# A change to a kernel

A Trainium2 kernel in Tile. Each change is traced through the code before it is run; then its result is given, and at the end why.

## The inputs

From the reference program:

~~~python
D_MODEL = 1024
BATCH = 1
SEQ = 512
DEPTH = 1
CTX_LEN = 256
GRID_W = 64
N_HEADS = 16
N_KV_HEADS = 4
GROUP = N_HEADS // N_KV_HEADS
HEAD_DIM = D_MODEL // N_HEADS
ATTN_WIDTH = N_HEADS * HEAD_DIM
KV_WIDTH = N_KV_HEADS * HEAD_DIM
WINDOW = 128
Q_BLOCK = 128
ROPE_BASE = 10000.0
CONV_WIDTH = D_MODEL
CONV_SIZE = 3
N_EXPERTS = 16
EXPERT_FF = D_MODEL
CAPACITY_FACTOR = 2
N_MOD = 6
IN_WIDTH = ATTN_WIDTH + 2 * KV_WIDTH + 3 * CONV_WIDTH + 2 * D_MODEL
EPS = 1e-6
NEG_INF = -1e30
CHUNK = 64
EXPAND = 2
E_A = EXPAND * D_MODEL // 2
E_B = EXPAND * D_MODEL // 2
A_GROUPS = 8
A_BLOCK = 128
B_GROUPS = 8
CONV_WIDTH_2 = 31
PLE_DIM = 256
NORM_EPS = 1e-6
LN_EPS = 1e-5
N_IN = 3 * E_A + 3 * E_B + 2 * D_MODEL
SPLIT_IDX = [E_A, 2 * E_A, 3 * E_A, 3 * E_A + E_B, 3 * E_A + 2 * E_B,
             3 * E_A + 3 * E_B, 3 * E_A + 3 * E_B + D_MODEL]
_drawn_inputs = setup_inputs
def setup_inputs(seed=0):
    out = dict(first_inputs(seed))
    for name, value in second_inputs(seed + 1).items():
        if name != "x":
            out[name + "_2"] = value
    return out
def setup_inputs(seed=0):
    import zlib
    import numpy as np
    out = dict(_drawn_inputs(seed))
    spreads = {}
    factors = {'ctx': 4.488,
     'b_mod': 2.902,
     'norm1_g': 6.328,
     'attn_sink': 8.0,
     'norm2_g': 28.949,
     'final_norm_g': 2.942,
     'b_in_2': 5.691,
     'a_ln_g_2': 22.746,
     'a_ln_b_2': 56.334,
     'a_bs_2': 8.874,
     'b_conv_b_2': 8.0,
     'b_gn_g_2': 16.178,
     'b_gn_b_2': 43.548,
     'ple_norm_g_2': 38.319,
     'c_ctx': 2.89}
    for name, (base, spread) in spreads.items():
        noise = np.random.default_rng([zlib.crc32(name.encode()), seed]).standard_normal(out[name].shape)
        drawn = base * np.exp(spread * noise) if base else spread * noise
        out[name] = jnp.asarray(drawn.astype(out[name].dtype))
    for name, factor in factors.items():
        out[name] = (out[name] * factor).astype(out[name].dtype)
    return out
~~~

## The kernel

This version passes the check below. Parts that the changes do not touch are left out, as marked.

~~~python
from contextlib import ExitStack
import numpy as np
import concourse.bass as bass
import concourse.tile as tile
from concourse import mybir
from concourse._compat import with_exitstack
F32 = mybir.dt.float32
F32R = mybir.dt.float32r
BF16 = mybir.dt.bfloat16
AF = mybir.ActivationFunctionType
OP = mybir.AluOpType
PSUM = bass.MemoryType.PSUM
T, D, L, HD, NE, CAP = 512, 1024, 256, 64, 16, 64
KT = D // 128
NT = T // 128
NEG = -1e30
# ... lines 17 to 25 left out
def _constants():
# ... lines 27 to 42 left out
    nxt = np.where(k <= q, 0.0, NEG).astype(np.float32)
    z = np.zeros((128, 128), np.float32)
    z2 = np.zeros((128, 256), np.float32)
    c[:, CL["mask"]] = np.concatenate([z2, prev, z, nxt, z2], 1)
# ... lines 47 to 50 left out
def tile_two_blocks(ctx: ExitStack, tc: tile.TileContext, a, out):
    nc = tc.nc
    ACT, DVE, PE, POOL, SP = nc.scalar, nc.vector, nc.tensor, nc.gpsimd, nc.sync
    ctx.enter_context(tc.manual_schedule())
    cp = ctx.enter_context(tc.tile_pool(name="cp", bufs=1))
# ... lines 56 to 77 left out
    def bank(name="pb", shape=(512,), dt=F32):
        return cur["ps"].tile([128] + list(shape), dt, name=name, tag="b")
# ... lines 80 to 90 left out
    xb = [big(f"x{i}", [2, D]) for i in range(2)]
    cb = big("ctx", [2, D])
    SP.dma_start(out=xb[0], in_=x_d[:, 0:2])
    for i, n in enumerate(("c", "c_ctx")):
# ... lines 95 to 103 left out
    for gi, g in enumerate(groups):
# ... lines 105 to 111 left out
    cw_rows, _ = rows("b_conv_w_2")
# ... lines 113 to 115 left out
    for d_, v in loads[:2]:
        ACT.dma_start(out=d_, in_=v)
# ... lines 118 to 132 left out
    def brows(tag, name, off=0, n=D, q=None):
        t_ = gp.tile([128, n], F32, name=tag + name, tag=tag)
# ... lines 135 to 141 left out
    def power(dst):
        POOL.tensor_tensor(dst, dst, mhalf.to_broadcast(list(dst.shape)), op=OP.pow)
# ... lines 144 to 149 left out
        p_ = bank()
        for i in range(n):
            PE.matmul(p_, zer[:, 0:128], zer, start=(i == 0), stop=(i == n - 1))
    def halves(w, *kind):
        return [(w[512 * h:512 * h + 512], 512 * n) + (kind if n and h else ()) for n in range(2) for h in range(2)]
    class Weights:
        def __init__(self, specs, allocs=None):
            self.allocs = {} if allocs is None else allocs
            self.specs, self.raw, self.parts = specs, {}, {}
            self.nd = self.ns = 0
        def load(self, upto):
            while self.nd <= min(upto, len(self.specs) - 1):
                w, c0 = self.specs[self.nd][:2]
# ... lines 163 to 168 left out
        def begin(self):
            while True:
# ... lines 171 to 173 left out
                kind = (self.specs[i] + (None,))[2]
# ... lines 175 to 187 left out
        def steps(self, i, n=4, lo_engine=None):
            if i < self.ns or i >= len(self.specs):
                return []
            st = []
            def step(j, second):
                if not st:
                    st.extend(self.begin())
                raw, hi, lo = st
                k = raw.shape[1] // n
                ks = slice(k * j, k * j + k)
                if second:
                    (lo_engine or DVE).tensor_tensor(lo[:, ks], raw[:, ks], hi[:, ks].bitcast(F32), op=OP.subtract)
                else:
                    ACT.activation(hi[:, ks], raw[:, ks], AF.Copy)
            return [lambda j=j: step(j // 2, j % 2) for j in range(2 * n)]
        def split(self, upto):
            while self.ns <= min(upto, len(self.specs) - 1):
                for f in self.steps(self.ns):
                    f()
        def get(self, i):
            if i not in self.parts and self.specs[i][2:] == ("raw",):
# ... lines 209 to 229 left out
        PE.matmul(ps, ah, bh, start=first, stop=False)
        PE.matmul(ps, ah, bl, start=False, stop=False)
        PE.matmul(ps, al, bh, start=False, stop=last)
    def gemm_ct(ps, w, m, xs, nk=KT):
        wh, wl = w
        ms = slice(m * 128, m * 128 + 128)
        for k in range(nk):
            mm3(ps, wh[:, k, ms], wl[:, k, ms], xs.hi(k), xs.lo(k), k == 0, k == nk - 1)
            yield
    def gemm_tc(ps, w, t, xs, nk=KT):
        wh, wl = w
        ts = slice(t * 128, t * 128 + 128)
        for k in range(nk):
            mm3(ps, xs.hi(k, ts), xs.lo(k, ts), wh[:, k], wl[:, k], k == 0, k == nk - 1)
            if k % 2:
                yield
    def run(gen):
        for _ in gen:
            pass
    RATE = 1.8
    class Filler:
# ... lines 251 to 254 left out
        def defer(self, steps, fn):
            self.late.append([steps, fn])
# ... lines 257 to 271 left out
        def share(self, rate):
            self.acc += rate
# ... lines 274 to 281 left out
        def run(self, gen):
            for _ in gen:
                self.tick()
    F = Filler()
    p_ = bank()
# ... lines 287 to 293 left out
        p_ = bank()
# ... lines 295 to 297 left out
        p_ = bank("pb", (256,))
# ... lines 299 to 305 left out
    def mod_cols(n, mr):
        p_ = bank("pb", (256,))
# ... lines 308 to 310 left out
        DVE.tensor_add(modc[:, c:c + 2, :], p_[:, 0:4].rearrange("p (a b) -> p a b", b=2),
                       column("b_mod", c, 2)[:, :, None].to_broadcast([128, 2, 2]))
# ... lines 313 to 318 left out
    def unit(t0, between=lambda: None):
# ... lines 320 to 322 left out
        rstd(rs[:, t0:t0 + 2], ss[:, t0:t0 + 2], D, 1e-6)
# ... lines 324 to 329 left out
    specs = [(w_in, 1024), (w_in, 1280), (w_in, 0)]
    mods = [(w_mod[512 * h:512 * h + 512], c, "raw") for c in (3072, 3584, 4096, 4608, 2048, 2560, 5120, 5632)
            for h in range(2)]
    for g in range(4):
        if g < 3:
            specs.append((w_in, 256 * (g + 1)))
        for c in (1536, 3584, 2560):
            specs.append((w_in, c + 256 * g))
            if len(mods) > 8:
                specs.append(mods.pop(0))
    for j in range(4):
        for p_ in ((w_in, 4608 + 256 * j), (w_pa1, 256 * j), (w_in, 5632 + 256 * j), (w_pc1, 256 * j)):
            specs.append(p_)
            if j in (1, 2):
                specs.append(mods.pop(0))
    specs += [(w_o1[512 * h:512 * h + 512], 512 * n) for h in range(2) for n in range(2)]
    W = Weights(specs)
    ci = [0]
    def nextw():
        i = ci[0]
        ci[0] += 1
        return i, W.get(i)
    W.load(0)
# ... lines 353 to 355 left out
    W.load(1)
# ... lines 357 to 361 left out
        p_ = bank()
# ... lines 363 to 369 left out
        p_ = bank("pb", (2, 256))
# ... lines 371 to 378 left out
    def gain1(k0):
        ks = slice(k0, k0 + 2)
        DVE.tensor_scalar(ga1[:, ks], modc[:, 8 + k0:10 + k0, :], 1.0, None, op0=OP.add)
        DVE.tensor_mul(ga1[:, ks], ga1[:, ks], column("norm1_g", k0, 2)[:, :, None].to_broadcast([128, 2, 2]))
# ... lines 383 to 389 left out
        DVE.tensor_scalar(l, t_, sc, sh, op0=OP.mult, op1=OP.add)
# ... lines 391 to 393 left out
        for p_ in banks:
# ... lines 395 to 424 left out
    st = W.steps(0)
    st.pop(0)()
    st.pop(0)()
# ... lines 428 to 433 left out
    wk = W.parts[0]
    kacc = [bank("ka") for _ in range(2)] + [kvc[:, 0:512]]
# ... lines 436 to 439 left out
    for f in st:
# ... lines 441 to 453 left out
    st1 = W.steps(1)
    unit(4, lambda: [st1.pop(0)() for _ in range(4)])
    for d_, v in loads[2:]:
        POOL.dma_start(out=d_, in_=v)
    wv = W.parts[1]
    vacc = [bank("va") for _ in range(2)] + [kvc[:, 512:1024]]
# ... lines 460 to 486 left out
    nextw(), nextw()
# ... lines 488 to 490 left out
    def rope(ps, t0):
        r = sp.tile([128, 2, 4, 64], F32, name="rope", tag="rope", bufs=1)
        s = sp.tile([128, 2, 4, 64], F32, name="ropes", tag="ropes", bufs=1)
        pv = ps.rearrange("p t (h d) -> p t h d", d=64)
        cs = C("cos").rearrange("p (t d) -> p t d", d=64)[:, t0:t0 + 2, None, :].to_broadcast([128, 2, 4, 64])
        DVE.tensor_mul(r, pv, cs)
# ... lines 497 to 499 left out
        for j in range(2):
            for h in range(2):
                DVE.tensor_mul(s5[:, j, :, h], p5[:, j, :, h, ::-1, :],
                               sn[:, t0 + j, None, h].to_broadcast([128, 4, 2, 16]))
# ... lines 504 to 507 left out
    def k_post(part):
# ... lines 509 to 511 left out
        k8 = kr.rearrange("p t h d -> p (t h) d")[:, :, None, :].to_broadcast([128, 8, 2, 64])
# ... lines 513 to 530 left out
    W.split(2)
# ... lines 532 to 536 left out
    W.load(3)
    sink8 = cp.tile([128, 16], F32, name="sink8")
    DVE.tensor_scalar(sink8, sink, 8.0, None, op0=OP.mult)
# ... lines 540 to 544 left out
    def ahead(nxt, step):
        if nxt and step >= lead[0]:
            nxt.pop(0)()
    def q_group(g):
        i, w = nextw()
        nxt = W.steps(i + 1)
# ... lines 551 to 562 left out
        for tp in range(2):
            pq = bank("pq", (2, 256))
            for j in range(2):
                for s, _ in enumerate(gemm_tc(pq[:, j], w, 2 * tp + j, hx)):
                    ahead(nxt, 8 * tp + 4 * j + s)
                    yield
# ... lines 569 to 573 left out
    def ct_chunk(xs, post, hooks=None):
        i, w = nextw()
        nxt = W.steps(i + 1)
        hooks = hooks or {}
        for m in range(2):
            p_ = bank()
            for s, _ in enumerate(gemm_ct(p_, w, m, xs)):
                ahead(nxt, 8 * m + s)
                for h in hooks.get(8 * m + s, ()):
                    h()
                yield
            post(m, p_)
    WIDE = [(t, h) for h in range(2) for t in range(NT)]
    DEEP = [(0, 0), (1, 0), (0, 1), (1, 1), (2, 0), (2, 1), (3, 0), (3, 1)]
    def tc512(xs, post, order, hooks=None, cut=False, split=True):
        ws, ps = {}, {}
        hooks = hooks or {}
        nxt = []
        for u, (t, h) in enumerate(order):
            if h not in ws:
                i, ws[h] = nextw()
                assert not nxt
                nxt = W.steps(i + 1) if split or not h else []
            pieces = 2 if cut and t == NT - 1 else 1
            if t not in ps:
                ps[t] = [bank() for c in range(pieces)]
            ts = slice(t * 128, t * 128 + 128)
            for c in range(pieces):
                cs = slice(c * 256, c * 256 + 256) if pieces > 1 else slice(0, 512)
                p_ = ps[t][c][:, 0:cs.stop - cs.start]
                for kk in range(4):
                    k = 4 * h + kk
                    mm3(p_, xs.hi(k, ts), xs.lo(k, ts), ws[h][0][:, kk, cs], ws[h][1][:, kk, cs], k == 0,
                        k == KT - 1)
                    if not c:
                        if nxt and (order is WIDE or u > 0 or kk):
                            r = 2 if order is DEEP and 1 not in ws else 1
                            for f in nxt[:r]:
                                f()
                            nxt = nxt[r:]
                        for f in hooks.get(4 * u + kk, ()):
                            f()
                if h:
                    post(t, cs, p_)
    def mod_hooks(h, dst, add, after):
        w = []
        def step(k):
            if not w:
                w.append(nextw()[1])
# ... lines 623 to 632 left out
    for i, (n, o) in enumerate((("b_mod", 3072), ("b_mod", 4096), ("norm2_g", 0))):
        v_ = bass.AP(tensor=a[n].tensor, offset=a[n].offset + o, ap=[[2, 128], [256, 4], [1, 2]])
        POOL.dma_start(out=bmp[:, 8 * i:8 * i + 8].rearrange("p (q k) -> p q k", k=2), in_=v_)
    def mod_columns(c, acc_):
        p_ = bank("pb", (4,))
        for j in range(4):
            cs = slice(256 * (j // 2) + j % 2, 256 * (j // 2) + 256, 2)
            PE.matmul(p_[:, j:j + 1], acc_[:, cs], onec, start=True, stop=True)
# ... lines 641 to 663 left out
    class Block:
# ... lines 665 to 706 left out
        def values(self):
# ... lines 708 to 710 left out
            for kk in range(nk + 1):
# ... lines 712 to 718 left out
                yield
# ... lines 720 to 726 left out
    def order():
        n = 0
        for g in range(4):
            if g < 3:
                yield q_group(g + 1)
            for post in conv_posts(g):
# ... lines 733 to 737 left out
                yield ct_chunk(hx, post, hooks)
# ... lines 739 to 748 left out
    for n, new in enumerate(blocks):
# ... lines 750 to 761 left out
        for _ in vals:
# ... lines 763 to 768 left out
    gp = ctx.enter_context(tc.tile_pool(name="gp", bufs=1, reuse_waits="tile"))
# ... lines 770 to 773 left out
    cur["ps"] = pb.enter_context(tc.tile_pool(name="psB", bufs=8, space=PSUM, reuse_waits="tile"))
# ... lines 775 to 778 left out
    one = gp.tile([128, 128], F32, name="one")
    DVE.memset(one, 1.0)
    def gate_start(tag, off):
        g_ = gp.tile([128, D], F32, name=tag, tag=tag)
        DVE.memset(g_, 0.0)
        ACT.dma_start(out=g_[0:1], in_=bass.AP(tensor=a["b_mod"].tensor, offset=a["b_mod"].offset + off,
                                               ap=[[0, 1], [1, D]]))
        return g_
    def gate_row(dst):
        p_ = bank()
        PE.matmul(p_, one, dst, start=True, stop=True)
# ... lines 790 to 800 left out
    elist = [(wmats[w][e][256 * q:256 * q + 256], 2, D) for p in range(8) for w in range(3)[:2 if p == 7 else 3]
# ... lines 802 to 807 left out
    def eload(tags):
        for tag in tags.split():
            i = len(etiles)
            if i < len(elist) and not (tag == "wr" and i >= len(elist) - 14):
                w, k, nc_ = elist[i]
                if tag == "X":
                    t_ = [gp.tile([128, D], F32, name="ewa", tag="g1b"),
                          cp.tile([128, CL["cmask"].start - nc0], F32, name="ewb", tag="cst2")[:, 0:D]]
# ... lines 816 to 825 left out
    for j in range(4):
# ... lines 827 to 837 left out
        for q, (xs, post) in enumerate(((hx, gate), (os_, proj_a), (hx, gate), (ys_, proj_c))):
# ... lines 839 to 849 left out
    xr = [big(f"xr{i}", [2, D]) for i in range(2)]
    W.load(len(specs) - 2)
# ... lines 852 to 855 left out
    def half(n):
        return slice(n * 512, n * 512 + 512)
# ... lines 858 to 864 left out
    def router_prep():
        p_ = bank("pb", (16,))
        for k in range(KT):
            PE.matmul(p_, sh2[:, k:k + 1].to_broadcast([128, 128]), wr_[:, k], start=(k == 0), stop=(k == KT - 1))
        DVE.tensor_scalar(rb, p_, -1.0, None, op0=OP.mult)
        DVE.scalar_tensor_tensor(wr_, wr_, -1.0, ga2[:, :, None].to_broadcast([128, KT, 16]), op0=OP.mult, op1=OP.mult)
    aff = gp.tile([128, NT, 32], F32, name="aff")
    DVE.memset(aff, 0.0)
    DVE.tensor_copy(aff[:, :, 16], C("tok"))
    x1_d = dp.tile([T, D], F32, name="x1_d")
# ... lines 875 to 877 left out
    lg = gp.tile([128, NT, 16], F32, name="lg")
# ... lines 879 to 882 left out
    tri_ = cp.tile([128, 512], BF16, name="tri_", tag="sT")
    tri, ones = tri_[:, 0:128], tri_[:, 128:256]
    ge = tri_[:, 256:384].rearrange("p (t c) -> p t c", t=NT)
    DVE.tensor_scalar(tri, C("mask")[:, 256:384], 0.0, None, op0=OP.is_equal)
# ... lines 887 to 889 left out
    def post_x1(t, s_, pv):
        DVE.tensor_mul(pv, pv, g1b[:, s_])
        DVE.tensor_add(xrow(t, s_), pv, xrow(t, s_))
    xTs = {}
    def half_T(t, n):
        p_ = bank("pT", (4, 128))
# ... lines 896 to 899 left out
        for sq in (late, not late):
            if sq:
                ACT.activation(tops, xrow(t, half(n)), AF.Square, accum_out=sq1[:, t, n:n + 1])
            else:
                ACT.activation(xTs[t], p_, AF.Copy)
    def rms(t):
        DVE.tensor_add(s1(t), sq1[:, t, 0:1], sq1[:, t, 1:2])
        rstd(s1(t), s1(t), D, 1e-6)
# ... lines 908 to 921 left out
        DVE.scalar_tensor_tensor(l, l, s1(t), rb, op0=OP.mult, op1=OP.add)
# ... lines 923 to 929 left out
    pw_d = dp.tile([128, NT, D], F32, name="pw_d")
    pw = {}
    def pw_load():
        pw["p"] = big("pk", [2, NT * 256])
        pw["w"] = big("wpl", [2, D])
# ... lines 935 to 943 left out
    def pw_tile(i):
        t, n = i // 2, i % 2
        p_ = bank("pw")
        for k in range(2):
            PE.matmul(p_, pw["p"][:, 1, k * 512 + t * 128:k * 512 + t * 128 + 128], pw["w"][:, k, half(n)],
                      start=(k == 0), stop=(k == 1))
            yield
        if t == 3:
            o = tops if n else affT
            ACT.activation(o, p_, AF.Copy)
            POOL.dma_start(out=pw_d[:, t, half(n)], in_=o)
        else:
            o = pw["p"][:, 0] if t == 2 else xe[:, t].rearrange("p k c -> p (k c)")
            ACT.activation(o[:, half(n)], p_, AF.Copy)
            if n:
                POOL.dma_start(out=pw_d[:, t], in_=o)
        yield
    sums = {}
    def out_quarter(u, n, h, hooks):
        i, w = nextw()
        nxt = W.steps(i + 1) if u < 3 else []
        for t in range(NT):
# ... lines 966 to 968 left out
            for kk in range(4):
                k = 4 * h + kk
                mm3(sums[n, t], mg.hi(k, ts), mg.lo(k, ts), w[0][:, kk], w[1][:, kk], k == 0, k == KT - 1)
                for f in nxt[:2]:
                    f()
                nxt = nxt[2:]
                for f in hooks.get(16 * u + 4 * t + kk, ()):
                    f()
            if h:
                post_x1(t, half(n), sums[n, t])
# ... lines 979 to 1018 left out
        DVE.max(out=m8, in_=a0)
# ... lines 1020 to 1040 left out
    PE.transpose(rt[:, 0, 0:16], thr.to_broadcast([16, 128]), ident[:16, :16])
    th = rt[:, 0, None, 0:16].to_broadcast([128, NT, 16])
# ... lines 1043 to 1045 left out
    PE.matmul(cnt, tri, ge, start=True, stop=False)
    for t in range(NT - 1):
        PE.matmul(cnt[:, t + 1:], ones, ge[:, t, None, :].to_broadcast([128, NT - 1 - t, 32]), start=False, stop=False)
    for t in range(NT):
        PE.matmul(cnt[:, :, 16:32], ones, ge[:, t, None, 0:16].to_broadcast([128, NT, 16]), start=False,
                  stop=(t == NT - 1))
    DVE.tensor_tensor(pp, ge, cnt, op=OP.mult)
    post = gp.tile([128, NT, 32], F32, name="post", tag="post")
# ... lines 1054 to 1058 left out
    def onehot(p):
        Gu[p] = tmp("Gu", (NT, 128))
        DVE.tensor_tensor(Gu[p].rearrange("p t (e s) -> p t e s", e=2),
                          C("iota")[:, None, None, :].to_broadcast([128, NT, 2, 64]),
                          post[:, :, 2 * p:2 * p + 2, None].to_broadcast([128, NT, 2, 64]), op=OP.is_equal)
    onehot(0)
    Gs = tmp("Gs", (NT, 128))
    DVE.tensor_mul(Gs, Gu[0], aff[:, :, 17:18].to_broadcast([128, NT, 128]))
# ... lines 1067 to 1076 left out
    def gates(p):
        p_ = bank("pg", (18,))
        for t in range(NT):
            PE.matmul(p_, Gu[p][:, t], aff[:, t, 0:18], start=(t == 0), stop=(t == NT - 1))
        if p:
            DVE.tensor_copy(ix[:, p:p + 1], p_[:, 16:17])
            DVE.tensor_copy(sl[:, p:p + 1], p_[:, 17:18])
        for e in range(2):
            es = slice(64 * e, 64 * e + 64)
            DVE.tensor_copy(gt_[es, p:p + 1], p_[es, 2 * p + e:2 * p + e + 1])
        if p:
            r = xe[:, p % 2].rearrange("p k c -> p (k c)")
            POOL.indirect_dma_start(out=r, out_offset=None, in_=x1_d,
                                    in_offset=bass.IndirectOffsetOnAxis(ap=ix[:, p:p + 1], axis=0))
            ACT.activation(r, r, AF.Copy, scale=sl[:, p:p + 1])
    def slots(p, n):
        r = xe[:, p % 2].rearrange("p k c -> p (k c)")
        p_ = bank("pg", (4, 128))
        for i in range(4):
            PE.transpose(p_[:, i], r[:, dcol(4 * n + i)], ident)
        for i in range(4):
            k = 4 * n + i
            DVE.tensor_scalar(xe[:, p % 2, k], p_[:, i], ga2[:, k:k + 1], sh2[:, k:k + 1], op0=OP.mult, op1=OP.add)
    GT = []
    def slots_T(p):
        if not p:
            GT.append(big2("GT", [4, 512], F32R))
        p_ = bank("pg", (512,))
        for t in range(NT):
            PE.transpose(p_[:, t * 128:t * 128 + 128], Gu[p][:, t], ident)
        ACT.activation(GT[0][:, p % 4], p_, AF.Copy)
    def pair_gemm(ps, i0, lhs, side=()):
        for q in range(4):
            for f in side[q:q + 1]:
                f()
            tiles = [etiles[i0 + 2 * q + e][0] for e in range(2)]
            for kk in range(2):
                k = 2 * q + kk
                for n in range(2):
                    for e in range(2):
                        PE.matmul(ps[64 * e:64 * e + 64, n], lhs(k, e), tiles[e][kk][:, n * 512:n * 512 + 512],
                                  start=(k == 0), stop=(k == KT - 1), tile_position=(0, 64 * e))
            for i in range(i0 + 2 * q, i0 + 2 * q + 2):
                if i not in (5, 9, 19):
                    eload(etiles[i][1])
    ybuf = {}
    def combine_half(p, t, n):
        p_ = bank("pg")
        lhs = GT[0][:, p % 4, t * 128:t * 128 + 128]
        if p == 7 and n:
            PE.matmul(p_, lhs.bitcast(F32), ylast, start=True, stop=True)
        else:
            PE.matmul(p_, lhs, ybuf[p][:, 0, n * 512:n * 512 + 512], start=True, stop=False)
            PE.matmul(p_, lhs, ybuf[p][:, 1, n * 512:n * 512 + 512], start=False, stop=True)
        DVE.tensor_add(xrow(t, half(n)), p_, xrow(t, half(n)))
    def combine(p, ts):
        for t in ts:
            for n in range(2):
                combine_half(p, t, n)
    def put_y(p, py, ns=(0, 1)):
        yt = {}
        for n in ns:
            yt[n] = tmp("yt")
            DVE.scalar_tensor_tensor(yt[n], py[n] if type(py) is list else py[:, n], gt_[:, p:p + 1], g2b[:, half(n)], op0=OP.mult, op1=OP.mult)
            ACT.activation(ybuf[p][:, 0, half(n)], yt[n], AF.Copy)
        for n in ns:
            DVE.tensor_sub(ybuf[p][:, 1, half(n)], yt[n], ybuf[p][:, 0, half(n)].bitcast(F32))
    ae = cp.tile([128, NT, 2], F32, name="ae")
    sq4 = cp.tile([128, NT, 2, 2], F32, name="sq4")
    xf = []
    def xrow2(t, s=slice(None)):
        return xf[t // 2][:, t % 2, s]
    def x2_half(t, n, tile_):
        combine_half(7, t, n)
        DVE.tensor_mul(xrow2(t, half(n)), xrow(t, half(n)), fng[:, half(n)])
        for i, row in enumerate((xrow, xrow2)):
            ACT.activation(tile_("sqx"), row(t, half(n)), AF.Square, scale=D ** -0.5,
                           accum_out=sq4[:, t, n, i:i + 1])
    w2 = a["w_in_2"][0]
    U0, V0, ZA0, AB0, AG0, ZB0, GA0, GB0 = (i * D for i in range(8))
# ... lines 1157 to 1163 stand in the diff
        specs += [(w2, GA0 + 256 * j), (a["w_pa_2"][0], 256 * j)]
    specs += [(w2, GB0 + 256 * j) for j in range(4)]
    specs += [(w2, ZB0 + 256 * j) for j in range(4)]
    specs += [(a["w_pb_2"][0], 256 * j) for j in range(4)]
    specs += halves(a["w_out_2"][0], "mx") + halves(a["w_ple_gate_2"][0])
    W = Weights(specs, {"mx": lambda sh: (big3("wxh", sh, F32R), big("wxl", sh, F32R))})
    ci[0] = 0
    lead[0] = 1
    cmat = identr
    rsel = None
    for p in range(8):
        i0 = 24 * p
        def xlhs(k, e):
            return xe[:, p % 2, k, 64 * e:64 * e + 64]
        pa_ = bank3("pa_")
        side = []
        if p == 0:
            side = [lambda k=k: gather(*k) for k in ((0, 1, 2), (3, 4), (5, 6), (7,))]
        else:
            side = [lambda: None] + [lambda t=t: combine(p - 1, t) for t in ((0,), (1,), (2, 3))]
        pair_gemm(pa_, i0, xlhs, side)
        hb = big("hb", [2, D])
        for n in range(2):
            ACT.activation(hb[:, 0, n * 512:n * 512 + 512], pa_[:, n], AF.Silu)
        pu = bank3("pu")
        side = [lambda: gates(p + 1) if p < 7 else None, lambda: gates(0) if not p else None]
        pair_gemm(pu, i0 + 8, xlhs, side)
        for n in range(2):
            DVE.tensor_mul(hb[:, 0, n * 512:n * 512 + 512], pu[:, n], hb[:, 0, n * 512:n * 512 + 512])
        slots_T(p)
        for n in range(2):
            p_ = bank("pg", (4, 128))
            for i in range(4):
                PE.transpose(p_[:, i], hb[:, 0, dcol(4 * n + i)], ident)
            d_ = hb[:, 1, n * 512:n * 512 + 512].rearrange("p (a b) -> p a b", b=128)
            if n:
                DVE.tensor_copy(d_, p_)
            else:
                ACT.activation(d_, p_, AF.Copy)
        if p < 6:
            onehot(p + 2)
        side = []
        if p < 7:
            slots(p + 1, 0)
            side = [lambda: None, lambda: slots(p + 1, 1)]
        if p == 5:
            fng = gp.tile([128, D], F32, name="fng", tag="g1b")
            cst3 = cp.tile([128, CL["cmask"].start - nc0], F32, name="cst3", tag="cst2")
            ACT.dma_start(out=fng, in_=brow("final_norm_g", 0, D))
        py = bank3("py")
        def hlhs(k, e):
            return hb[:, 1, k * 128 + 64 * e:k * 128 + 64 * e + 64]
        if p < 7:
            pair_gemm(py, i0 + 16, hlhs, side)
            ybuf[p] = big("yb", [2, D], F32R)
            put_y(p, py)
            continue
        i0 += 16
        W.load(1)
        py = [py[:, 0], bank3("py1")[:, 0]]
        xf.extend(big(f"xf{i}", [2, D]) for i in range(2))
        strip = gp.tile([128, 128], F32R, name="strip", tag="post")
        rsel = strip[0:64, 96:104]
        DVE.tensor_scalar(strip, ident, 0.0, None, op0=OP.mult)
        for z in range(2):
            DVE.tensor_scalar(strip[:, 31 + 32 * z:32 + 32 * z], ident[:, 0:1], 0.0, 1.0 / 128, op0=OP.mult, op1=OP.add)
        DVE.tensor_add(rsel, ident[0:64, 0:8], ident[0:64, 32:40])
        DVE.tensor_scalar(cmat, ident, -1.0 / 128, None, op0=OP.add)
        ybuf[p] = big("yb", [2, D], F32R)
        for n in range(2):
            for q, (k0, nk) in enumerate(lasts[n]):
                if n and q == 2:
                    for t in range(2):
                        x2_half(t, 0, tmp)
                if n and q == 3:
                    for t in range(2, NT):
                        x2_half(t, 0, tmp)
                tiles = [etiles[i0 + e][0] for e in range(2)]
                i0 += 2
                for k in range(k0, k0 + nk):
                    for e in range(2):
                        PE.matmul(py[n][64 * e:64 * e + 64], hlhs(k, e), tiles[e][k - k0], start=(k == 0),
                                  stop=(k == KT - 1), tile_position=(0, 64 * e))
            if n:
                ylast = hb[:, 0, half(1)]
                DVE.scalar_tensor_tensor(ylast, py[1], gt_[:, p:p + 1], g2b[:, half(1)], op0=OP.mult, op1=OP.mult)
            else:
                put_y(p, py, [n])
    pc.close()
    pq2.close()
    cv = ctx.enter_context(tc.tile_pool(name="cv", bufs=9, reuse_waits="tile"))
    bp3 = ctx.enter_context(tc.tile_pool(name="bp3", bufs=4, reuse_waits="tile"))
    tq = ctx.enter_context(tc.tile_pool(name="tq", bufs=3, reuse_waits="tile"))
    cur["ps"] = ctx.enter_context(tc.tile_pool(name="psD", bufs=8, space=PSUM, reuse_waits="tile"))
    def big3(name, shape, dt=F32):
        return bp3.tile([128] + shape, dt, name=name, tag="B3")
    def tm(name="t", shape=(512,)):
        return tq.tile([128] + list(shape), F32, name=name, tag="t")
    bvb = cst3[:, 0:D]
# ... lines 1263 to 1282 stand in the diff
        DVE.scalar_tensor_tensor(ae[:, t, 0:1], sq4[:, t, 0, 0:1], 1e-6, sq4[:, t, 1, 0:1], op0=OP.add, op1=OP.add)
        DVE.tensor_add(ae[:, t, 1:2], sq4[:, t, 0, 1:2], sq4[:, t, 1, 1:2])
        DVE.scalar_tensor_tensor(ae[:, t, 1:2], ae[:, t, 0:1], 1e-6, ae[:, t, 1:2], op0=OP.mult, op1=OP.add)
        power(ae[:, t])
    def x2_diag(t):
        DVE.tensor_scalar(dg[:, t], ident, ae[:, t, 1:2], None, op0=OP.mult)
    def xf_row(t):
        ACT.activation(xrow2(t), xrow2(t), AF.Copy, scale=ae[:, t, 0:1])
    w0 = W.steps(0)
    def w0_do(n):
        for _ in range(n):
            w0.pop(0)()
    hT = {}
    def h2_T(t, k):
        if not t:
            hT[k] = bank("hT", (NT, 128))
        PE.matmul(hT[k][:, t], xrow2(t, slice(k * 128, k * 128 + 128)), dg[:, t], start=True, stop=True)
    def h2_put(k):
        p_ = hT.pop(k).rearrange("p a b -> p (a b)")
        g_ = column("norm_g_2", k)
        ACT.activation(h2.hi(k), p_, AF.Copy, scale=g_)
        DVE.scalar_tensor_tensor(h2.lo(k), p_, g_, h2.hi(k).bitcast(F32), op0=OP.mult, op1=OP.subtract)
    K0 = 6
    for t in range(NT):
        x2_half(t, 1, lambda name: jk)
        if t:
# ... lines 1309 to 1314 stand in the diff
            h2_T(t, k)
    x2_stats(NT - 1)
    x2_diag(NT - 2)
    for k in range(K0):
        h2_T(NT - 2, k)
    w0_do(2)
    x2_diag(NT - 1)
    for k in range(K0):
        h2_T(NT - 1, k)
        h2_put(k)
        if k in (1, 3):
            w0_do(2)
    def first_chunk(post):
        i, (wh, wl) = 0, W.parts[0]
        ci[0] = 1
        ps = [bank() for m in range(2)]
        nxt = W.steps(1)
        for k in range(KT):
            if k == 6:
                W.parts.pop(0)
            for z, (w_, x_) in enumerate(((wh, h2.hi), (wl, h2.hi), (wh, h2.lo))):
                for m in range(2):
                    PE.matmul(ps[m], w_[:, k, m * 128:m * 128 + 128], x_(k), start=(k == 0 and z == 0),
                              stop=(k == KT - 1 and z == 2))
            if k in (1, 2):
                for t in range(NT):
                    h2_T(t, k + 5)
                h2_put(k + 5)
            if k == 3:
                w0_do(2)
            if k > 3:
                for f in nxt[:2]:
                    f()
                nxt = nxt[2:]
        for m in range(2):
            post(m, ps[m])
    wsb = big3("wsb", [2, 8, 128])
    wsT = big3("wsT", [2, 8, 128])
    cmk = cst3[:, D + 192:D + 320]
    def spatial_load():
        POOL.dma_start(out=wsb[:, 0], in_=a["a_ws_2"][0].rearrange("g i j -> i g j"))
        POOL.dma_start(out=wsb[:, 1].rearrange("p a b -> p (a b)"), in_=brow("a_bs_2", 0, D))
        POOL.dma_start(out=cmk, in_=a["consts"][:, CL["cmask"]])
        POOL.dma_start(out=bvb, in_=brow("b_in_2", V0, D))
    def spatial_mask():
        DVE.tensor_mul(wsb[:, 0], wsb[:, 0], cmk[:, None, :].to_broadcast([128, 8, 128]))
    def spatial_T(n):
        p_ = bank("pT", (4, 128))
        for g in range(4):
            PE.transpose(p_[:, g], wsb[:, 0, 4 * n + g], ident)
        ACT.activation(wsT[:, 0, 4 * n:4 * n + 4], p_, AF.Copy)
    def spatial_bias(n):
        p2 = bank("pT", (4, 128))
        PE.matmul(p2, one, wsT[:, 0, 4 * n:4 * n + 4], start=True, stop=True)
        for g in range(4):
            DVE.scalar_tensor_tensor(wsT[:, 1, 4 * n + g], p2[:, g], column("a_ln_b_2", 4 * n + g),
                                     wsb[:, 1, 4 * n + g], op0=OP.mult, op1=OP.add)
    bhooks = {0: ({}, {}), 1: ({}, {1: [spatial_mask], 6: [lambda: spatial_T(0)], 9: [lambda: spatial_T(1)],
                                    11: [lambda: spatial_bias(0)], 14: [lambda: spatial_bias(1)]}),
              2: ({}, {4 * t: [lambda t=t: xf_row(t)] for t in range(NT)}), 3: ({}, {})}
    BG = []
    def bg(n):
        while n > 0 and BG:
            for f in BG.pop(0):
                if f:
# ... lines 1380 to 1391 stand in the diff
        ACT.activation(gsp[:, 0], src, AF.Copy)
        POOL.tensor_tensor(gsp[:, 1], src, gsp[:, 0].bitcast(F32), op=OP.subtract)
    def conv_tap(ct, k):
        def f():
            if k == 0:
                co[ct] = cv.tile([128, 512], F32, name="co", tag="cv")
                DVE.tensor_scalar(co[ct], cin[ct][:, 0:512], ctap(0, ct), column("b_conv_b_2", ct), op0=OP.mult,
                                  op1=OP.add)
            else:
                DVE.scalar_tensor_tensor(co[ct], cin[ct][:, k:k + 512], ctap(k, ct), co[ct], op0=OP.mult, op1=OP.add)
        return f
    def gn_center(ct):
        p_ = bank()
        for z in range(2):
            PE.matmul(p_, cmat, gsp[:, z], start=(z == 0), stop=(z == 1))
        sq = tm("sq")
        ACT.activation(sq, p_, AF.Square)
        ACT.activation(co[ct], p_, AF.Copy)
        sqs[ct] = sq
    sqs = {}
    def gn_var(ct):
        for z in range(2):
            PE.matmul(pvar[:64], strip[:, 31 - ct:95 - ct], gsp[:, z], start=(ct == 0 and z == 0),
                      stop=(ct == 7 and z == 1))
    def gn_steps(ct):
        return [lambda: gn_split(co[ct]), lambda: gn_center(ct), lambda: gn_split(sqs.pop(ct)), lambda: gn_var(ct)]
    def conv_bg(ct):
        gn = dict(zip((2, 7, 11, 16), gn_steps(ct - 1))) if ct else {}
        for k in range(31):
            BG.append([conv_tap(ct, k), gn.get(k)])
    for j in range(4):
        sg = {}
        def post_g(m, p_):
            sg[m] = tm("sg")
            ACT.activation(sg[m], p_, AF.Sigmoid, bias=column("b_in_2", (AG0 // 128) + 2 * j + m))
        def post_ab(m, p_):
            ct = 2 * j + m
            cin[ct] = cv.tile([128, 542], F32, name="cin", tag="cv")
            DVE.memset(cin[ct][:, 0:30], 0.0)
            DVE.scalar_tensor_tensor(cin[ct][:, 30:542], p_, column("b_in_2", (AB0 // 128) + ct), sg[m], op0=OP.add,
                                     op1=OP.mult)
            conv_bg(ct)
        if j:
            run_bg(ct_chunk(h2, post_g, bhooks[j][0]), 0.55)
        else:
            spatial_load()
# ... lines 1438 to 1449 stand in the diff
    def v_norm(t):
        r = v[t // 2][:, t % 2]
        ACT.activation(r, r, AF.Identity, bias=vr[:, 1, t:t + 1], scale=vr[:, 0, t:t + 1])
    vhooks = {0: [v_stats], 3: [v_shift]}
    for t in range(NT):
        vhooks[5 + 3 * t] = [lambda t=t: v_norm(t)]
    def mix(names):
        n = [0]
        def f(name, shape, dt=F32):
            n[0] += 1
            return (big3 if names[n[0] - 1] else big)(name, shape, dt)
        return f
    ya = Split("ya", 512, mix((1, 1, 0, 0)))
    ug = big3("ug", [4, 512])
    for j in range(4):
        def post_u(m, p_):
            ct = 2 * j + m
            ACT.activation(ug[:, ct % 4], p_, AF.Gelu_apprx_tanh, bias=column("b_in_2", ct))
        def mixed(m):
            ct = 2 * j + m
            u_ = ug[:, ct % 4]
            pm = bank("pm", (4, 128))
            for n in range(4):
                PE.matmul(pm[:, n], v[n // 2][:, n % 2, ct * 128:ct * 128 + 128], wsT[:, 0, ct], start=True, stop=True)
            t_ = tm()
            tv = t_.rearrange("p (n i) -> p n i", n=4)
            DVE.scalar_tensor_tensor(tv, pm, column("a_ln_g_2", ct),
                                     wsT[:, 1, ct][:, None, :].to_broadcast([128, 4, 128]), op0=OP.mult, op1=OP.add)
            DVE.tensor_mul(u_, u_, t_)
        def post_z(m, p_):
            ct = 2 * j + m
            t_ = tm()
            ACT.activation(t_, p_, AF.Silu, bias=column("b_in_2", (ZA0 // 128) + ct))
            DVE.tensor_mul(t_, t_, ug[:, ct % 4])
            ya.put(ct, t_)
        run_bg(ct_chunk(h2, post_u, {} if j else vhooks), 0.5)
        run_bg(ct_chunk(h2, post_z, {3: [lambda: mixed(0)], 6: [lambda: mixed(1)]}), 0.5)
    ma = [big(f"ma{i}", [4, 512]) for i in range(2)]
    for j in range(4):
        def post_ga(m, p_):
            ct = 2 * j + m
            ACT.activation(ma[ct // 4][:, ct % 4], p_, AF.Sigmoid, bias=column("b_in_2", (GA0 // 128) + ct))
        def post_pa(m, p_):
            ct = 2 * j + m
            DVE.tensor_mul(ma[ct // 4][:, ct % 4], p_, ma[ct // 4][:, ct % 4])
        run_bg(ct_chunk(h2, post_ga), 0.65)
        run_bg(ct_chunk(ya, post_pa), 0.65)
    gb = [big3(f"gb{i}", [4, 512]) for i in range(2)]
    for j in range(4):
        def post_gb(m, p_):
            ct = 2 * j + m
            ACT.activation(gb[ct // 4][:, ct % 4], p_, AF.Sigmoid, bias=column("b_in_2", (GB0 // 128) + ct))
        if j < 3:
            run_bg(ct_chunk(h2, post_gb), 0.75)
    bg(10000)
    def gn_rstd():
        rv = tm("rv")[0:64]
        DVE.tensor_scalar(rv, pvar[:64], 1e-5, None, op0=OP.add)
        ACT.activation(rv, rv, AF.Sqrt)
        DVE.reciprocal(rv, rv)
        ACT.activation(rvs, rv, AF.Copy)
        DVE.tensor_sub(rvs[32:64], rv[32:64], rvs[32:64].bitcast(F32))
    rvs = cv.tile([64, 512], F32R, name="rvs", tag="cv")
    gl = gn_steps(7)
    run(ct_chunk(h2, post_gb, {1: [gl[0]], 4: [gl[1]], 6: [gl[2]], 10: [gl[3]], 13: [gn_rstd]}))
    yb = Split("yb", 512, mix((1, 1, 0, 0)))
    for j in range(4):
        def hn(m):
            ct = 2 * j + m
            pr = bank("pr")
            PE.matmul(pr, rsel[:, ct:ct + 1].to_broadcast([64, 128]), rvs, start=True, stop=True)
            DVE.tensor_mul(co[ct], pr, co[ct])
            ACT.activation(co[ct], co[ct], AF.Silu, bias=column("b_gn_b_2", ct), scale=column("b_gn_g_2", ct))
        def post_zb(m, p_):
            ct = 2 * j + m
            t_ = tm()
            ACT.activation(t_, p_, AF.Silu, bias=column("b_in_2", (ZB0 // 128) + ct))
            DVE.tensor_mul(t_, t_, co[ct])
            yb.put(ct, t_)
        hooks = {3: [lambda: hn(0)], 6: [lambda: hn(1)]}
        run(ct_chunk(h2, post_zb, hooks))
# ... lines 1531 to 1547 left out
    def norm3(t):
# ... lines 1549 to 1551 left out
        x3r[t] = [cv.tile([128, 512], F32, name="x3r", tag="cv") for _ in range(2)]
        for n in range(2):
            DVE.scalar_tensor_tensor(x3r[t][n], xrow2(t, half(n)), r, plg[:, half(n)], op0=OP.mult, op1=OP.mult)
# ... lines 1555 to 1562 left out
    def post_x3(n, t, cs, p_):
        DVE.tensor_add(xrow2(t, half(n)), p_, xrow2(t, half(n)))
        ACT.activation(tm("jk"), xrow2(t, half(n)), AF.Square, scale=D ** -0.5, accum_out=sq2[:, t, n:n + 1])
    tc512(m2, lambda *x: post_x3(0, *x), WIDE)
    x4 = Split("x4", 512, mix((1, 1, 0, 0)))
    tc512(m2, lambda *x: post_x3(1, *x), DEEP,
          {14: [lambda: norm3(0)], 18: [lambda: norm3(1)], 20: [lambda: put_x3(0)], 26: [lambda: norm3(2)],
           28: [lambda: put_x3(1)]})
    pwt = [big(f"pw{i}", [2, D]) for i in range(2)]
# ... lines 1572 to 1574 left out
    def gate_x4(cs, p_):
        t_ = tm()[:, 0:cs.stop - cs.start]
        ACT.activation(t_, p_, AF.Sigmoid)
        return t_
    def add_x4(t, cs, t_):
        DVE.tensor_mul(t_, pwt[t // 2][:, t % 2, cs], t_)
        DVE.tensor_add(xrow2(t, cs), t_, xrow2(t, cs))
    def square_x4(t, cs, i):
        ACT.activation(tm("jk")[:, 0:cs.stop - cs.start], xrow2(t, cs), AF.Square, scale=D ** -0.5,
                       accum_out=sq3[:, t, i:i + 1])
    def finish(t):
# ... lines 1586 to 1590 left out
        DVE.scalar_tensor_tensor(xrow2(t, half(1)), xrow2(t, half(1)), r, fgb[:, half(1)], op0=OP.mult, op1=OP.mult)
        SP.dma_start(out=out_d[:, t, half(1)], in_=xrow2(t, half(1)))
        ACT.activation(xrow2(t, half(0)), xrow2(t, half(0)), AF.Copy, scale=r)
        SP.dma_start(out=out_d[:, t, half(0)], in_=xrow2(t, half(0)))
    def post_x4a(t, cs, p_):
        t_ = gate_x4(cs, p_)
        add_x4(t, cs, t_)
        square_x4(t, cs, 0)
        DVE.tensor_mul(xrow2(t, cs), xrow2(t, cs), fgb[:, cs])
    def post_x4b(t, cs, p_):
        cs = slice(512 + cs.start, 512 + cs.stop)
        t_ = gate_x4(cs, p_)
        if t < NT - 1:
            add_x4(t, cs, t_)
            square_x4(t, cs, 1)
            if t < NT - 2:
                finish(t)
        elif cs.stop < D:
            finish(t - 1)
            add_x4(t, cs, t_)
        else:
            square_x4(t, slice(512, 768), 1)
            add_x4(t, cs, t_)
            square_x4(t, cs, 2)
            finish(t)
    tc512(x4, post_x4a, WIDE, {3: [lambda: put_x3(2)], 7: [lambda: put_x3(3)]})
    tc512(x4, post_x4b, DEEP, None, True, False)
# ... lines 1618 to 1622 left out
def kernel(**inputs):
# ... lines 1624 to 1630 left out
    out = nc.dram_tensor("out", (1, T, D), F32, kind="ExternalOutput").ap()
# ... lines 1632 to 1635 left out
~~~

## The check

Each version is built for the chip and then run in the instruction-level simulator with its race detector on. The run must end, and the outputs must be finite and agree with the reference within bounds. A version can fail by a data race, a semaphore race, a deadlock, NaN or inf, wrong values, a read of memory that it has not written, or a refusal by the build. The simulator fills memory that was never written with NaN and refuses most reads of bytes that still belong to an earlier tile. Tile gives a tile its slot at its first write; tiles of one tag take their slots in the order in which the code first writes them, while other ready work may be reordered; a deadlock over slots is found when the kernel is built. The race detector takes semaphore waits and drains, with what follows from them, as order. Queue order serves between TensorE's matmuls and transposes, except in the row-tile case below; on another engine it does not order a compute instruction's write after an earlier compute instruction's read, whatever the distance. It also counts as data races, when nothing orders them, two engines on one PSUM bank and 32-partition quadrant, reads included; two matmuls from different row tiles of one tiling mode into one bank and quadrant; and two Pool instructions in which different Q7 cores both read or both write the same 16 partitions, the cores being counted from each operand's start partition. A wait on an engine's compute instruction covers its earlier compute instructions. Most reads of SBUF or PSUM bytes last written under another tensor's name are refused, padding included.

## Change 1, to the kernel above

~~~diff
--- before.py
+++ after.py
@@ -1157,7 +1157,7 @@
     specs = []
     for j in range(4):
         specs += [(w2, AG0 + 256 * j), (w2, AB0 + 256 * j)]
-    specs += [(w2, V0 + 256 * j) for j in range(4)]
+    specs += halves(w2[:, V0:V0 + D])
     for j in range(4):
         specs += [(w2, U0 + 256 * j), (w2, ZA0 + 256 * j)]
     for j in range(4):
@@ -1263,20 +1263,11 @@
     st = gp.tile([128, NT, 4, 6], F32, name="st")
     mv = cp.tile([128, NT, 2], F32, name="mv")
     v = [big(f"v{i}", [2, D]) for i in range(2)]
-    def v_chunk(j):
-        i, w = nextw()
-        nxt = W.steps(i + 1)
-        for tp_ in range(2):
-            p_ = bank("pv", (2, 256))
-            for jj in range(2):
-                for s, _ in enumerate(gemm_tc(p_[:, jj], w, 2 * tp_ + jj, h2)):
-                    ahead(nxt, 8 * tp_ + 4 * jj + s)
-                    yield
-            d_ = v[tp_][:, :, 256 * j:256 * j + 256]
-            DVE.tensor_add(d_, p_, bvb[:, 256 * j:256 * j + 256][:, None, :].to_broadcast([128, 2, 256]))
-            ACT.activation(d_, d_, AF.Gelu_apprx_tanh)
-            for jj in range(2):
-                DVE.bn_stats(st[:, 2 * tp_ + jj, j], v[tp_][:, jj, 256 * j:256 * j + 256])
+    def post_v(n, t, cs, p_):
+        d_ = v[t // 2][:, t % 2, half(n)]
+        DVE.tensor_add(d_, p_, bvb[:, half(n)])
+        ACT.activation(d_, d_, AF.Gelu_apprx_tanh)
+        DVE.bn_stats(st[:, t, n], d_)
     dg = cv.tile([128, NT, 128], F32, name="dg", tag="cv")
     jk = cv.tile([128, 512], F32, name="jk", tag="cv")
     def x2_stats(t):
@@ -1309,6 +1300,9 @@
             x2_stats(t - 1)
         if t > 1:
             x2_diag(t - 2)
+    p_ = bank()
+    for i in range(13):
+        PE.matmul(p_[:, 0:384], tri, tri_[:, 0:384], start=(i == 0), stop=(i == 12))
     h2 = Split("h2", 512)
     for t in range(2):
         for k in range(K0):
@@ -1380,12 +1374,14 @@
                     f()
             n -= 1
     bgf = [0.0]
+    def some_bg(rate):
+        bgf[0] += rate
+        k = int(bgf[0])
+        bgf[0] -= k
+        bg(k)
     def run_bg(gen, rate):
         for _ in gen:
-            bgf[0] += rate
-            k = int(bgf[0])
-            bgf[0] -= k
-            bg(k)
+            some_bg(rate)
     cin, co = {}, {}
     gsp = gp.tile([128, 2, 512], F32R, name="gsp", tag="g2b")
     def gn_split(src):
@@ -1438,12 +1434,12 @@
             first_chunk(post_g)
             pvar = bank("pvar", (512,))
         run_bg(ct_chunk(h2, post_ab, bhooks[j][1]), 0.55)
-    for j in range(4):
-        run_bg(v_chunk(j), 0.5)
+    for n in range(2):
+        tc512(h2, lambda *x: post_v(n, *x), WIDE, {s: [lambda: some_bg(0.5)] for s in range(32)})
     vr = cp.tile([128, 2, NT], F32, name="vr")
     def v_stats():
         for t in range(NT):
-            DVE.bn_aggr(mv[:, t], st[:, t].rearrange("p a b -> p (a b)"))
+            DVE.bn_aggr(mv[:, t], st[:, t, 0:2].rearrange("p a b -> p (a b)"))
         rstd(vr[:, 0], mv[:, :, 1], 1, 1e-5)
     def v_shift():
         DVE.scalar_tensor_tensor(vr[:, 1], mv[:, :, 0], -1.0, vr[:, 0], op0=OP.mult, op1=OP.mult)
~~~

### Trace

1. The diff, hunk by hunk.
 - Specs: four `(w2, V0 + 256*j)` entries become `halves(w2[:, V0:V0 + D])`, which is four entries of 512 rows by 512 columns.
 - `v_chunk` goes. `post_v(n, t, cs, p_)` comes, touching `v`, `bvb`, `st` and a PSUM bank of tag "b".
 - Thirteen bf16 matmuls go into a fresh `bank()`, reading `tri` and `tri_[:, 0:384]`.
 - `some_bg` is split out of `run_bg`.
 - The V loop becomes two `tc512(..., WIDE, hooks)` calls.
 - `bn_aggr` reads `st[:, t, 0:2]`.

2. Spec order against use. `halves` runs `for n in range(2) for h in range(2)`, so the entries are (n0,h0), (n0,h1), (n1,h0), (n1,h1). With no `kind`, each is a 2-tuple. `tc512` with WIDE visits h=0 for t=0..3 and then h=1, calling `nextw()` at u=0 and u=4. The call for n=0 therefore takes rows 0..511 then 512..1023 of columns 0..511, and n=1 takes columns 512..1023. In `k = 4*h + kk`, row block `kk` of half h pairs with `xs.hi(k, ts)`, which matches. The count stays at four entries, so every later `ci` index is unmoved.

3. Can the loader take this view? `w, c0 = self.specs[self.nd][:2]` is printed and the lines after it are left out. Other entries, such as `w_mod[512*h:512*h+512]` at c=3072 and `halves(a["w_out_2"][0], ...)`, show that 512-row views and wide-pitch matrices are both served. The new view has row pitch N_IN and local columns 0 and 512. Nothing printed suggests the pitch is rebuilt from the view's width. A raw part of [4, 512] holds 2048 floats, as does [8, 256].

4. Split steps. `k = raw.shape[1] // n` is 4//4 = 1, giving 8 steps per part. Before V, `ct_chunk` for AB j=3 has 16 positions with `lead[0] = 1`, so it pops all 8 steps of the first V part. In `tc512`, WIDE pops one per kk: u=0 and u=1 use all eight, and `assert not nxt` at u=4 holds. At u=4 and u=5 the next eight go, which for n=1 are those of `(w2, U0)`. The first `ct_chunk(h2, post_u, ...)` then finds its part split.

5. PSUM slots in the V phase. `psD` has 8 slots of tag "b". `pvar` keeps one from its first write until `gn_rstd`. `tc512` holds four banks across h=0 and h=1, and `gn_center` adds one short-lived bank, making six. Going to n=1, the new four may meet up to four old ones that are still draining, which makes nine or ten with the extras.
 Question: can PE wait for a slot whose release depends on later PE work? Each old bank is released by the DVE add of `post_v`, whose matmuls are already behind on PE. DVE's conv taps ahead of it need `cin` and columns of `cols` written long before, and `co`, which the taps themselves write on DVE, and the `gn_*` work between has its matmuls at the same place in PE order. The wait resolves.

6. Accumulation per bank. Each `ps[t]` starts with `k == 0` and stops at `k == 7`. Between the two halves other matmuls touch only other banks, so no `first_mm` clears the partial sum. The Trainium skill's PSUM page limits that clear to the bank and its quadrants. The output is 512 fp32, exactly one 2 KiB bank.

7. `post_v` operands. `p_` is [128, 512], `d_ = v[t//2][:, t%2, half(n)]` is [128, 512] and `bvb[:, half(n)]` is [128, 512]. Only one DVE input is in PSUM. `bvb` is loaded by `spatial_load()` before the first chunk under the name `cst3`. `lambda *x: post_v(n, *x)` runs inside the same trip, so n is right. Each row receives `bn_stats` twice, over 512 elements each, into `st[:, t, 0]` and `st[:, t, 1]`.

8. Statistics. `st` is still [128, NT, 4, 6], and slots 2 and 3 are now unwritten. Does anything read them? `bn_aggr` reads `st[:, t, 0:2]`, 12 contiguous values, all written. The equal groups of 512 give the same mean and variance over 1024. The Trainium skill states no width limit for this instruction.

9. Background rate. The old path yielded 4 times per row tile: 2·2·4 = 16 per chunk, 64 in all. The new hooks have keys 0..31 in each of two calls, and `4*u + kk` spans 0..31, again 64. At 0.5 each, 32 groups run from BG in both versions. `some_bg` keeps the same `bgf` carry and is defined before its use. Hooks run before `post`, and `gsp`, `co` and `sqs` are not touched by `post_v`. The use of "cv" and "t" tiles is unchanged in total and order.

10. The thirteen added matmuls. `tri_` is [128, 512] BF16 and columns 0:384 are read. `tri` is written by the `is_equal`. `ones` and `ge` fill 128:256 and 256:384, and both were already read in full by the `cnt` matmuls: `ge` as [128, 4, 32], `ones` as a stationary operand. All bytes are therefore written under `tri_`. Columns 384:512 are not touched.
 Has `tri_` lost its slot by then? It sits in `cp` under tag "sT". No printed line after it allocates that tag; the later reuses shown are "cst2", "post", "g1b" and "g2b". Some lines in between are left out.

11. The bank of those matmuls. The tile is [128, 512], the output 384 fp32, start at i=0 and stop at i=12, all full-row. Nothing reads it, so no NaN or stale read arises, and the zeroing loop with `zer` has the same pattern. Then `hT` takes six banks; the four `pg` banks of `x2_half` come free through DVE adds already queued, and the warm-up bank once its matmuls end. Live count is at most 6 + 1 plus draining ones, with no cycle. PE queue order covers the next TensorE write to it.

12. Names. The top-level `p_` and `n` are rebound. The printed closures that use those names bind their own or run at once, and `st`, `v` and `tri` still name the tiles described.

13. Weighing. No step found a fault. The riskiest new access is the late read of `tri_[:, 0:384]`, closed by `PE.matmul(cnt, tri, ge, ...)` and the `ones` matmuls, which already needed every one of those bytes. The next is the four held banks beside `pvar`, closed by `bufs=8` and the release in `post_v`. The unseen loader lines and tag uses leave a small remainder. The forecast is that the version passes.

Verdict before the run: it passes the check (chance of passing: 86 in 100).

### Result

The version passed the check. It also gave the right result on a Trainium2 chip.

## Why change 1 passed

A near version read memory that it had not written, or went out of bounds:

~~~text
RuntimeError: Attempt to read data for sbuf tensor tri__5069 (id: 458) accessed memory that's potentially conflicting with
  - sT_105 (line 288, id: 21)
~~~

From that version to this one:

~~~diff
--- before.py
+++ after.py
@@ -1261,5 +1261,5 @@
         return tq.tile([128] + list(shape), F32, name=name, tag="t")
     bvb = cst3[:, 0:D]
-    st = gp.tile([128, NT, 2, 6], F32, name="st")
+    st = gp.tile([128, NT, 4, 6], F32, name="st")
     mv = cp.tile([128, NT, 2], F32, name="mv")
     v = [big(f"v{i}", [2, D]) for i in range(2)]
@@ -1302,6 +1302,6 @@
             x2_diag(t - 2)
     p_ = bank()
-    for i in range(10):
-        PE.matmul(p_, tri, tri_, start=(i == 0), stop=(i == 9))
+    for i in range(13):
+        PE.matmul(p_[:, 0:384], tri, tri_[:, 0:384], start=(i == 0), stop=(i == 12))
     h2 = Split("h2", 512)
     for t in range(2):
@@ -1440,5 +1440,5 @@
     def v_stats():
         for t in range(NT):
-            DVE.bn_aggr(mv[:, t], st[:, t].rearrange("p a b -> p (a b)"))
+            DVE.bn_aggr(mv[:, t], st[:, t, 0:2].rearrange("p a b -> p (a b)"))
         rstd(vr[:, 0], mv[:, :, 1], 1, 1e-5)
     def v_shift():
~~~

The place most likely to break was the late reuse of `tri_` as a throwaway matmul operand. The tile is [128, 512] BF16 under tag "sT", a tag an earlier tile also used. The printed views cover `tri` 0:128, `ones` 128:256 and `ge` 256:384. No printed view covers the last 128 columns, 256 of 1024 bytes per partition.

The passing version reads `tri_[:, 0:384]`, and the earlier `cnt` matmuls already read all three views under the same name. The writes of `ones` and `ge` stand in left-out lines.

The near version passed the whole `tri_` as the moving operand. Its message refuses a read of `tri__5069` because the bytes may belong to `sT_105`, the earlier tile. The tail columns are the only bytes that the narrowed read removes.

The deciding rule, that the simulator refuses most reads of bytes that still belong to an earlier tile, comes from the check and the message. The values would not reach an output, since no printed line reads this `p_`; the near version on the chip is not run.

The trace in hindsight. The forecast was right. Step 10 decided it: it bounded the read to 0:384, matched each third to a view the `cnt` matmuls had read, and noted that columns 384:512 stay untouched. The recounts hold: 64 background ticks at 0.5 give 32 groups, eight split steps per part, and four held banks plus `pvar` plus one from `gn_center` make six. Step 3 rested on the left-out loader lines, and step 10 on left-out writes and tag uses. The pass settles both for this kernel, and also step 5's doubt about a deadlock over the eight banks.

To carry over. When a change adds matmuls that reuse an old scratch tile only as filler, check that each column of the operand slice was written under that tile's own name, even if the result is never read.
